# A change to a kernel

A Trainium2 kernel in raw Bass. Each change is traced through the code before it is run; then its result is given, and at the end why.

## The inputs

From the reference program:

~~~python
D_MODEL = 1024
BATCH = 1
SEQ = 512
DEPTH = 2
GRID_W = 64
CTX_LEN = 256
HEAD_DIM = 64
D_MIX = D_MODEL
A_HEADS = D_MIX // (2 * HEAD_DIM)
A_DIM = A_HEADS * HEAD_DIM
B_Q_HEADS = D_MIX // (2 * HEAD_DIM)
B_KV_HEADS = max(1, B_Q_HEADS // 4)
B_Q_DIM = B_Q_HEADS * HEAD_DIM
B_KV_DIM = B_KV_HEADS * HEAD_DIM
C_HEADS = D_MIX // HEAD_DIM
C_DIM = C_HEADS * HEAD_DIM
EVEN_SPLITS = (3 * A_DIM, A_DIM, A_HEADS, A_HEADS, A_HEADS, A_HEADS, B_Q_DIM, B_KV_DIM, B_KV_DIM)
IN_EVEN = sum(EVEN_SPLITS)
IN_ODD = 3 * C_DIM
SHORT_CONV = 3
DELTA_CHUNK = 64
Q_BLOCK = 128
NA_ROWS_MAX = 8
NA_COLS = 16
ROPE_THETA = 10000.0
N_EXPERTS = 16
EXPERT_FF = D_MODEL
EC_CAPACITY = 2
N_EVEN = (DEPTH + 1) // 2
N_ODD = DEPTH // 2
EPS = 1e-6
F32 = jnp.float32
kernel_name = 'hybrid_deltanet_gqa_natten_ecmoe_dit'
~~~

The reference program's inputs, by name, type and shape:

~~~text
x: float32 [1, 512, 1024]
c: float32 [1, 1024]
ctx: float32 [1, 256, 1024]
c_ctx: float32 [1024]
ada_w: float32 [2, 1024, 6144]
ada_b: float32 [2, 6144]
ln1_g: float32 [2, 1024]
ln2_g: float32 [2, 1024]
even_w_in: float32 [1, 1024, 2848]
even_conv_w: float32 [1, 3, 1536]
even_a_log: float32 [1, 2, 8]
even_dt_bias: float32 [1, 2, 8]
even_out_norm_g: float32 [1, 64]
even_q_norm_g: float32 [1, 64]
even_k_norm_g: float32 [1, 64]
even_w_out: float32 [1, 1024, 1024]
odd_w_in: float32 [1, 1024, 3072]
odd_rpb: float32 [1, 16, 15, 31]
odd_w_out: float32 [1, 1024, 1024]
router_w: float32 [2, 1024, 16]
expert_w_gate: float32 [2, 16, 1024, 1024]
expert_w_up: float32 [2, 16, 1024, 1024]
expert_w_down: float32 [2, 16, 1024, 1024]
final_norm_g: float32 [1024]
~~~

## The kernel

This version passes the check below. Parts that the changes do not touch are left out, as marked.

~~~python
from contextlib import ExitStack
import numpy as np
import concourse.bass as bass
from concourse import mybir
from concourse.alu_op_type import AluOpType as ALU
ACT = mybir.ActivationFunctionType
AX = mybir.AxisListType.X
F32 = mybir.dt.float32
P = 128
D = 1024
KT = D // P
CTX, LAT = 256, 512
TOK = CTX + LAT
CT, LT = CTX // P, LAT // P
NT = CT + LT
HD = 64
# ... lines 17 to 21 left out
RING = 8
# ... lines 23 to 30 left out
MODROWS = ((0, 1), (4, 3), (2, 5))
# ... lines 32 to 57 left out
        first = np.clip(qc - 8, 0, 48)
# ... lines 59 to 112 left out
def build(nc, t, out):
    ctx = ExitStack()
    with ctx:
# ... lines 116 to 119 left out
        ps = ctx.enter_context(nc.psum_tensor("ps", [P, 8, 512], F32))
        hs = sb("h", NT * D)
        H = hs[:, :].rearrange("p (t d) -> p t d", t=NT)
# ... lines 123 to 129 left out
        MOD = modT_t[:, :].rearrange("p (l v i k) -> p l v i k", l=2, v=2, i=6)
# ... lines 131 to 135 left out
        SCALE = scale_t[:, :].rearrange("p (l w v k) -> p l w v k", l=2, w=2, v=2)
# ... lines 137 to 142 left out
        def region(first, words, pattern=None, **kw):
            assert first + words <= WORK, (first, words, WORK)
            ap = work[:, first:first + words]
            return ap.rearrange(pattern, **kw) if pattern else ap
# ... lines 147 to 275 left out
        def norm_act(act, n, tiles, junk, ctx_too, w, A, ready, by_tile=False):
# ... lines 277 to 297 left out
            for k in range(KT):
                act.wait_ge(tr_ok, KT * runs + k + 1)
                nc.scalar.activation(A[:, k, 0:CTX], ps[:, 2 * (k % 2) + 1, 0:CTX], ACT.Identity,
                                     scale=SCALE[:, int(n[-1]), w, 1, k:k + 1], bias=MOD[:, int(n[-1]), 1, 3 * w, k:k + 1]) \
# ... lines 302 to 325 left out
        def norm_pe(pe, n, tiles, xn, ctx_too):
            runs, tiles0, ctx0 = before(n)
            pe.wait_ge(xn_ok, tiles0 + len(tiles))
            for k in range(KT):
# ... lines 330 to 333 left out
                for tt in tiles:
                    bank, col = (2 * (k % 2) + 1, tt * P) if tt < CT else (2 * (k % 2), (tt - CT) * P)
# ... lines 336 to 346 left out
        GB = region(15040, NT * 32, "p (t d w h) -> p t d w h", t=NT, d=2, w=2)
# ... lines 348 to 350 left out
        EG, EK, EGL, GLAST = small(3), small(4), small(5), small(6)
# ... lines 352 to 403 left out
        def first_turn_pe(pe, k):
# ... lines 405 to 410 left out
            for tt in range(NT):
                bank, col = (2 * (k % 2) + 1, tt * P) if tt < CT else (2 * (k % 2), (tt - CT) * P)
                tr = pe.transpose(ps[:, bank, col:col + P], XN[:, tt, cols(k)], IDENT)
            tr.then_inc(tr_ok, 1)
        def first_turned_act(act):
# ... lines 416 to 420 left out
            for k in range(KT):
                nc.scalar.activation(A[:, k, 0:CTX], A[:, k, 0:CTX], ACT.Identity,
                                     scale=SCALE[:, 0, 0, 1, k:k + 1], bias=MOD[:, 0, 1, 0, k:k + 1]).then_inc(ac_ok, 1)
# ... lines 424 to 486 left out
        def v4(ap):
            return ap.rearrange("p (t d h) -> p t d h", t=NT, d=2)
# ... lines 489 to 607 left out
        def gqa_pe(pe):
# ... lines 609 to 612 left out
            def scores(n):
# ... lines 614 to 622 left out
                for e, bank, first, width in parts:
                    col = 256 if (e, bank) == (1, 1) else 0
# ... lines 625 to 688 left out
        def gqa_dve(dve, step):
# ... lines 690 to 707 left out
            def inverse(tt):
# ... lines 709 to 775 left out
        QKVT = region(20900, NT * 3 * 512, "p (t n) -> p t n", t=NT)
# ... lines 777 to 797 left out
        def conv_pe(pe):
            def back(c):
# ... lines 800 to 806 left out
                for tt in range(NT):
                    bank, col = (b, (tt - CT) * P) if tt >= CT else (b + 1, tt * P)
# ... lines 809 to 825 left out
        def conv_act(act):
# ... lines 827 to 830 left out
            for c in range(CONV_TILES + 3):
# ... lines 832 to 851 left out
                if c in DECAYS_AT:
                    b = DECAYS_AT[c]
                    act.wait_ge(decay_in[b % 2], 32 * sum(len(batch) for batch in DECAYS[b % 2:b + 1:2]))
# ... lines 855 to 888 left out
        ORDER = [(0, 0), (1, 1), (1, 0), (0, 1), (2, 0), (5, 1), (3, 0), (4, 1), (4, 0), (3, 1), (5, 0), (2, 1)]
        RUNS = [(0, 4), (4, 6), (6, 12)]
        FIRST = 4
        def heads(first, n=P):
            return region(first, 8 * n, "p (h n) -> p h n", h=8)
        WX = ring_t[:, :].rearrange("p (s h n) -> p s h n", s=8, h=8)
        RMS = [region(0, 4096, "p (s h n) -> p s h n", s=4, h=8), WX[:, 4:8]]
        GTS = [H[:, 2:4, 0:512], H[:, 2:4, 0:512], region(19288, 1024, "p (t n) -> p t n", t=2)]
# ... lines 897 to 904 stand in the diff
        KTR = region(16200, NT * 512, "p (t q n) -> p t q n", t=NT, q=4)
# ... lines 906 to 913 stand in the diff
            return H[:, 2 + 2 * (tt % 2):4 + 2 * (tt % 2), 0:512]
        def RM(g):
            return RMS[g % 2]
        def EB(n):
            return EBS[n % 4]
        def attn(i, h):
            if i < FIRST:
                return H[:, 2 + 2 * (i % 2) + h // 4, h % 4 * P:(h % 4 + 1) * P]
            return ATB[:, i % 2, h, :]
        dn_qk, dn_zero = sem("dn_qk"), sem("dn_zero")
        row_land, tile_out = ([sem(f"{n}{b}") for b in range(4)] for n in ("row_land", "tile_out"))
        tile_in = [sem(f"tile_in{b}") for b in range(2)]
        (dn_e, dn_rb, dn_t, dn_kt, dn_qt, dn_rm, dn_eye, dn_v, dn_wd, dn_lp, dn_la, dn_ld, dn_cp, dn_cd, dn_ktl, dn_ok, dn_ra) = (
            sem("dn_" + n) for n in "e rb t kt qt rm eye v wd lp la ld cp cd ktl ok ra".split())
        GT_, V32_, G64_, VAB_ = range(4)
        def spilled(b, count):
            return 16 * (count + (2 * NT if b in (0, 3) else 0))
        def lp(stage, g, t_, d=1):
            return 12 * g + ((t_ + 1, 2 + t_ + 1)[stage] if stage < G64_ else 4 * (stage - 1) + 2 * t_ + d + 1)
        def lv(stage, g, t_):
# ... lines 934 to 939 stand in the diff
                done = [("rr", i)] if i == lo else []
                done += [("vn", i)] if ORDER[i][1] == 0 else []
# ... lines 942 to 949 stand in the diff
        def last_of(i):
            return i + 1 in [hi for _, hi in RUNS]
        def cp(what, i):
            first = 5 * i if first_of(i) else 5 * i - 2
            return {"ks": first + 1, "qs": first + 2, "x": 5 * i + 3, "sm": 5 * i + (4 if last_of(i) else 6),
                    "av": 5 * i + (5 if last_of(i) else 7)}[what]
        def cd(what, i):
            return VECTOR_COUNT[what, i]
        def ce(what, i):
            return 2 * 2 * NT + SCALAR_COUNT[what, i]
        def w_slots(g):
            return 4 if g == 2 else 0
        def w_slot(tt, d):
            g = [tt in pair for pair in GROUPS].index(True)
            return w_slots(g) + 2 * GROUPS[g].index(tt) + d
# ... lines 965 to 970 left out
        def dnorm_act(act):
            act.wait_ge(cv_outd, AK // P)
            act.wait_ge(cv_outa, AK // P)
            for tt in range(NT):
                if tt >= 2:
                    act.wait_ge(head_ss, NT + tt - 1)
                nc.scalar.activation(DJ(tt), QKVT[:, tt, 0:AK].rearrange("p (w n) -> p w n", w=2), ACT.Square).then_inc(head_sq, 1)
# ... lines 978 to 981 left out
        def dnorm_sums_dve(dve):
            for tt in range(NT):
                dve.wait_ge(head_sq, NT + tt + 1)
                nc.vector.tensor_reduce(DSS[:, 0, tt * 16:tt * 16 + 16].rearrange("p (w h) -> p w h", w=2),
                                        DJ(tt).rearrange("p w (h d) -> p w h d", d=HD), AX, ALU.add).then_inc(head_ss, 1)
# ... lines 987 to 1004 left out
        def packed(s):
            return H[:, 4 + s // 2, s % 2 * 256:s % 2 * 256 + 256].rearrange("p (h c) -> p h c", h=8)
        def gram_bank(t_, h):
            return 4 - 4 * t_ + 2 * (h % 2) + h // 4
# ... lines 1009 to 1031 stand in the diff
                for h in range(8):
                    r = slice(64 * (h % 2), 64 * (h % 2) + 64)
                    o = h // 2 % 2 * 256
                    mm = pe.matmul(ps[:, gram_bank(t_, h), o:o + 256], KTR[r, tt, h // 2, :], kq_both(tt, r, h // 2),
# ... lines 1036 to 1045 stand in the diff
            for t_ in range(2):
                for d in range(2):
                    s = 2 * t_ + d
                    for h in range(8):
                        for b in range(2):
                            a, c = slice(64 * b, 64 * b + 32), slice(64 * b + 32, 64 * b + 64)
                            o = d * 256 + h * 32
# ... lines 1053 to 1060 stand in the diff
                for d in range(2):
                    s = 2 * t_ + d
                    for h in range(8):
                        o = d * 256 + h * 32
                        for b in range(2):
                            a, c = slice(64 * b, 64 * b + 32), slice(64 * b + 32, 64 * b + 64)
                            gt, v = GT[c, t_, o:o + 32], VUP[c, 8 * s + h, :]
                            if d == 0 or b == 1:
                                mm = pe.matmul(ps[a, LBANK[t_][b], o:o + 32], gt, v, start=True, stop=True)
# ... lines 1070 to 1082 stand in the diff
                        low = t64[0:64, t_, h, :] if d == 0 else WX[0:64, w_slots(g) + s, h, 0:64]
# ... lines 1084 to 1091 stand in the diff
                        pe.wait_ge(dn_ld, lv2(G64_, t_))
                    else:
                        pe.wait_ge(dn_la, lv(G64_, g, t_))
                    for h in range(8):
                        gg = g64(g, s)[64:128, h, :]
                        if d == 0:
                            mm = pe.matmul(ps[0:64, LBANK[t_][d], h * 64:h * 64 + 64], gg,
                                           WX[64:128, w_slots(g) + s, h, 64:128], start=True, stop=True)
                        else:
# ... lines 1101 to 1108 stand in the diff
            else:
                pe.wait_ge(dn_e, ce("vn", i))
        def chunk_first_pe(pe, i):
            tt, d = ORDER[i]
            if i >= 2:
                pe.wait_ge(dn_cd, cd("s", i - 2))
                pe.wait_ge(dn_ok, i - 1)
            if i == RUNS[2][0] + 1:
                pe.wait_ge(yt_ok, 2)
            for q in range(4):
                mm = pe.matmul(ps[:, i % 2, q * P:(q + 1) * P], KTR[:, tt, q, :], S[:, d, q, :], start=True, stop=True)
            mm.then_inc(dn_cp, 1)
# ... lines 1121 to 1169 stand in the diff
                for b in range(4):
                    r = slice(32 * b, 32 * b + 32)
                    last = nc.scalar.copy(packed(s)[r], RM(g)[r, s, :, 32 * b:32 * b + 32])
            last.then_inc(dn_ra, 1)
        def decay_act(act, n):
# ... lines 1175 to 1178 left out
            last.then_inc(dn_e, 1)
        def decay_exp_act(act, n):
            act.wait_ge(dn_e, first_decay(n) + n + 1)
            nc.scalar.activation(DECAY(n), DECAY(n), ACT.Exp, scale=-1.0).then_inc(dn_e, 1)
        def turned_act(act, n):
# ... lines 1184 to 1197 stand in the diff
                act.wait_ge(dn_lp, lp(GT_, g, t_))
# ... lines 1199 to 1212 stand in the diff
                    nc.scalar.copy(w[64:96, 0, t_, :, 96:128], pair_psum(slice(64, 96), LBANK[t_][1], 0))
                    nc.scalar.copy(t64[64:96, t_, :, 32:64], pair_psum(slice(64, 96), LBANK[t_][1], 1))
                    nc.scalar.copy(w[96:128, 1, t_, :, 64:96], pair_psum(slice(96, 128), LBANK[t_][1], 1))
# ... lines 1216 to 1229 stand in the diff
                if g < 2:
                    act.wait_ge(dn_lp, lp(VAB_, g, t_, 1))
# ... lines 1232 to 1253 stand in the diff
            pack_act(act, 0)
            turned_act(act, 2)
# ... lines 1256 to 1274 stand in the diff
                chunk_act(act, i)
                if i == 9:
# ... lines 1277 to 1280 left out
        def prep_dve(dve, g, step):
            for t_ in range(2):
                dve.wait_ge(dn_t, 4 * g + t_ + 3)
                if t_ == 0:
                    dve.wait_ge(rm_in[g % 2], 64 * (g // 2 + 1) + (IN_B if g == 1 else 0))
                for s in (2 * t_, 2 * t_ + 1):
                    r = RM(g)[:, s].rearrange("p (b e) n -> p b e n", e=2)
                    nc.vector.tensor_tensor(r, gram_view(t_, 0), r, ALU.mult).then_inc(dn_rm, 1)
                for s in (2 * t_, 2 * t_ + 1):
                    n = 4 * g + s
                    dve.wait_ge(row_land[n % 4], 16 * (g + 1))
                    e = EB(n).rearrange("p (b e) n -> p b e n", e=2)
                    nc.vector.tensor_tensor(e, gram_view(t_, 1), e, ALU.mult).then_inc(dn_rm, 1)
        class Inverse:
            def __init__(self, dve, g, step):
                self.g, self.step, self.done = g, step, 0
# ... lines 1297 to 1303 stand in the diff
                    o = OUTER[:, 0:k * (j + 1)].rearrange("p (i c) -> p i c", i=k)
                    self.step(nc.vector.tensor_tensor(o, bc(NB[:, j + 1:32, j:j + 1], [P, k, j + 1]),
# ... lines 1306 to 1325 stand in the diff
                    nc.vector.tensor_scalar(GT[96:128, t_, :], ps[96:128, LBANK[t_][1], :], -1.0, None, ALU.mult) \
                        .then_inc(dn_ld, 1)
                elif stage == V32_:
                    nc.vector.tensor_copy(w[64:96, 0, t_, :, 96:128], pair_psum(slice(64, 96), LBANK[t_][1], 0))
                    nc.vector.tensor_copy(t64[64:96, t_, :, 32:64], pair_psum(slice(64, 96), LBANK[t_][1], 1))
                    nc.vector.tensor_copy(w[96:128, 1, t_, :, 64:96], pair_psum(slice(96, 128), LBANK[t_][1], 1)) \
                        .then_inc(dn_ld, 1)
                elif stage == G64_:
                    nc.vector.tensor_scalar(g64(g, 2 * t_ + 1)[64:128].rearrange("p h n -> p (h n)"),
                                            ps[64:128, LBANK[t_][1], :], -1.0, None, ALU.mult).then_inc(dn_ld, 1)
                else:
                    nc.vector.tensor_copy(w[64:128, 1, t_, :, 0:64],
                                          ps[64:128, LBANK[t_][1], :].rearrange("p (h n) -> p h n", h=8)).then_inc(dn_ld, 1)
        def col(v):
            return bc(v.unsqueeze(2), [P, 8, HD])
        def chunk_rest_dve(dve, i, step):
# ... lines 1342 to 1360 stand in the diff
            dve.wait_ge(dn_e, ce("decay", i))
# ... lines 1362 to 1381 stand in the diff
                chunk_new_dve(dve, i, step)
                if i + 1 < hi:
                    chunk_rest_dve(dve, i + 1, step)
                inverse.steps(between)
                chunk_end_dve(dve, i, step)
                if beside:
                    beside(i)
        def dn_dve(dve, step):
# ... lines 1390 to 1414 stand in the diff
                elif i == 9:
                    gated_sums(dve, 2)
                elif i == 10:
# ... lines 1418 to 1424 stand in the diff
            gated_sums(dve, 5)
            for n in (4, 5):
                gated_inverse(dve, step, n, n + 1)
# ... lines 1428 to 1434 stand in the diff
            first = flat[:, 0:32]
            nc.gpsimd.memset(bass.AP(first.tensor, first.offset, [first.ap[0], [33, 32]]), 1.0).then_inc(dn_eye, 1)
        def decay_pool(pool, n):
            tt, d = PREP[n]
            pool.wait_ge(dn_e, decays_to(n) + n + 1)
            if n >= 1:
                pool.wait_ge(tile_out[0], 16 * n)
            beta = GB[:, tt, d, 1, :].rearrange("p (t h) -> p t h", t=2)
            nc.gpsimd.tensor_tensor(BETA, DECAY(n), bc(beta.unsqueeze(3), [P, 2, 4, P]), ALU.mult).then_inc(dn_rb, 1)
# ... lines 1444 to 1451 stand in the diff
                r = slice(32 * b, 32 * b + 32)
                for d in range(2):
                    last = nc.gpsimd.tensor_copy(w[r, d, :, :, 32 * b:32 * b + 32], diag((VUP, VLO)[d], d)[r])
# ... lines 1455 to 1471 stand in the diff
                decay_pool(pool, n)
            pool.wait_ge(cv_c, CONV_TILES)
            nc.gpsimd.memset(S.rearrange("p d q n -> p (d q n)"), 0.0)
# ... lines 1475 to 1488 stand in the diff
            levels_pool(pool, 2)
            for i in range(6, 12):
                keys_pool(pool, i)
        yb_in = sem("yb_in")
        def grouped_turned(sp):
            sp.wait_ge(dn_lp, lp(VAB_, 2, 1, 1))
# ... lines 1495 to 1497 left out
            sp.wait_ge(dn_cp, cp("x", 5))
            stream_units(sp, U_OUT0, U_OUT0 + 1)
            stream_units(sp, U_OUT0 + 3, U_OUT0 + 4)
        def decays_in(sp, b):
            for n in DECAYS[b]:
                tt, d = PREP[n]
                for half in range(2):
                    first = 16 * d + 4 * half
# ... lines 1506 to 1525 left out
        def dn_sync(sp):
            def decay(n):
# ... lines 1528 to 1597 left out
        def gated_inverse(dve, step, lo, hi):
            dve.wait_ge(head_rt, 2 + hi - 1)
            step(nc.vector.reciprocal(OSS[:, 2, 8 * lo:8 * hi], OSS[:, 1, 8 * lo:8 * hi]))
        def gated_gain(dve, step, n):
            zs = ZS[:, YORDER[n], :].rearrange("p (h d) -> p h d", d=HD)
            step(nc.vector.tensor_tensor(zs, zs, bc(GO.unsqueeze(1), [P, 8, HD]), ALU.mult))
        def gated_scale(dve, step, n):
            tt = YORDER[n]
            o = YC[:, tt, 0:512].rearrange("p (h d) -> p h d", d=HD)
            step(nc.vector.tensor_tensor(o, o, bc(OSS[:, 2, sums_of(n)].unsqueeze(2), [P, 8, HD]), ALU.mult))
            nc.vector.tensor_tensor(YC[:, tt, 0:512], YC[:, tt, 0:512], ZS[:, tt, :], ALU.mult).then_inc(og_ok, 1)
        YBANK = [1, 3, 1, 3, 7, 4]
        def yt_pe(pe, n):
            pe.wait_ge(og_ok, n + 1)
            if n == 2:
                pe.wait_ge(dn_ok, len(ORDER))
            for k in range(4):
                tr = pe.transpose(ps[:, YBANK[n], k * P:(k + 1) * P], YC[:, YORDER[n], k * P:(k + 1) * P], IDENT)
            tr.then_inc(yt_tr, 1)
# ... lines 1617 to 1899 left out
        NPAIR = NE // 2
# ... lines 1901 to 2043 left out
        def landings(l, p, i, u0):
            n = 24 * p + i
            s = n % SLOTS[l]
            first = u0 // RING + 3 * NPAIR * l if s < 8 else 3 if s < 12 else 6
# ... lines 2048 to 2835 left out
~~~

## The check

Each version is built for the chip and then run in the instruction-level simulator with its race detector on. The run must end, and the outputs must be finite and agree with the reference within bounds. A version can fail by a data race, a semaphore race, a deadlock, NaN or inf, wrong values, a read of memory that it has not written, or a refusal by the build. The simulator fills memory that was never written with NaN and refuses most reads of bytes that still belong to an earlier tile.

## Change 1, to the kernel above

~~~diff
--- before.py
+++ after.py
@@ -897,8 +897,8 @@
         EBS = [heads(4096), heads(5120), heads(6144), heads(19288)]
         VLO = region(7168, 1024, "p (m n) -> p m n", m=32)
         NB = region(8192, 1024, "p (c r) -> p c r", c=32)
-        T64S = [H[:, first:first + 2, 0:512].rearrange("p t (h n) -> p t h n", h=8) for first in (0, 4)] + [
-            region(8192, 1024, "p (t h n) -> p t h n", t=2, h=8)]
+        T64S = [H[:, 0:2, 0:512].rearrange("p t (h n) -> p t h n", h=8)] + [
+            region(first, 1024, "p (t h n) -> p t h n", t=2, h=8) for first in (20900, 16200)]
         WB = region(9216, 1024, "p (i c) -> p i c", i=32)
         VUP = region(10240, 1024, "p (m n) -> p m n", m=32)
         OUTER = region(11264, 256)
@@ -906,8 +906,20 @@
         S = region(30504, 1024, "p (d q n) -> p d q n", d=2, q=4)
         DO = heads(31528, HD)
         ATB = region(5120, 2048, "p (b h n) -> p b h n", b=2, h=8)
-        RR, VN = heads(7168, HD), heads(7680, HD)
-        KTL = region(10240, 1024, "p (b h n) -> p b h n", b=2, h=8)
+        SECOND_TILE = 20900 + 3 * 512
+        def RR(i):
+            return heads(7168 if i < FIRST else SECOND_TILE, HD)
+        def VN(i):
+            return heads(7680 if i < FIRST else SECOND_TILE + 512, HD)
+        def KTL(i):
+            return heads(10240 + 512 * (i % 2) if i < FIRST else (SECOND_TILE + 1024, 20900 + 1024)[i % 2], HD)
+        ON_SCALAR = (0, 4)
+        def x_bank(i):
+            return i % 2 if i in range(*RUNS[1]) else 4
+        def sm_bank(i):
+            return 2 + i % 2 if i in range(*RUNS[1]) else 5
+        def av_bank(i):
+            return i % 2 if i in range(*RUNS[1]) else 6 + i % 2
         DSS = region(20312, 96 * 3, "p (w n) -> p w n", w=3)
         DSILU = region(20600, 1)
         def DJ(tt):
@@ -934,6 +946,8 @@
             return 8 * g + 2 * stage + t_ + 1
         def lv2(stage, t_):
             return 2 * stage + t_ + 1
+        def ktl_done(i):
+            return sum(k not in ON_SCALAR for k in range(i + 1))
         VECTOR_COUNT, SCALAR_COUNT = {}, {}
         for lo, hi in RUNS:
             for i in range(lo, hi):
@@ -942,8 +956,8 @@
                 done += [("rr", i + 1)] if i + 1 < hi else []
                 for key in done + [("s", i)]:
                     VECTOR_COUNT[key] = len(VECTOR_COUNT) + 1
-                for what in ("decay", "vn", "do"):
-                    if what != "vn" or ORDER[i][1] == 1:
+                for what in ("ktl", "decay", "vn", "do"):
+                    if i in ON_SCALAR if what == "ktl" else what != "vn" or ORDER[i][1] == 1:
                         SCALAR_COUNT[what, i] = len(SCALAR_COUNT) + 1
         def first_of(i):
             return i in [lo for lo, _ in RUNS]
@@ -1009,23 +1023,28 @@
         def gram_view(t_, w):
             g = ps[:, 4 - 4 * t_:8 - 4 * t_, :].rearrange("p (e b) (x w n) -> p (b x) e w n", e=2, x=2, w=2)
             return g[:, :, :, w, :]
+        def turn_banks(g, t_):
+            return (t_, 2 + t_) if g == 2 else (4 - 4 * t_, 5 - 4 * t_)
         def prep_pe(pe, g):
             if g == 0:
                 pe.wait_ge(cv_outd, CONV_TILES - 1)
                 pe.wait_ge(cv_outa, CONV_TILES - 1)
             elif g == 2:
-                pe.wait_ge(dn_ok, FIRST)
+                pe.wait_ge(dn_cd, cd("rr", FIRST - 1))
+                pe.wait_ge(dn_e, ce("do", FIRST - 1))
             for t_, tt in enumerate(GROUPS[g]):
                 pe.wait_ge(dn_qk, 2 * g + t_ + 1)
                 if g == 1:
                     pe.wait_ge(dn_rm, muls(0, 2 * t_ + 1))
                 for c in range(8):
-                    bank = gram_bank(t_, 0) + (1 if c < 4 else 0)
+                    bank = turn_banks(g, t_)[1 if c < 4 else 0]
                     tr = pe.transpose(ps[:, bank, c % 4 * P:(c % 4 + 1) * P], QKVT[:, tt, c * P:(c + 1) * P], IDENT)
                 tr.then_inc(dn_t, 1)
             for t_, tt in enumerate(GROUPS[g]):
                 pe.wait_ge(dn_kt, 2 * g + t_ + 1)
                 pe.wait_ge(dn_qt, 2 * g + t_ + 1)
+                if g == 2 and t_ == 0:
+                    pe.wait_ge(dn_ok, FIRST)
                 if g == 0:
                     pe.wait_ge(cv_outd, CONV_TILES)
                     pe.wait_ge(cv_outa, CONV_TILES)
@@ -1036,10 +1055,8 @@
                                    start=True, stop=True)
                 mm.then_inc(dn_t, 1)
         LBANK = [(4, 5), (6, 7)]
-        def levels_pe(pe, g, beside=None):
-            rm, t64, GT = RM(g), T64S[g], GTS[g]
-            if g == 2:
-                pe.wait_ge(dn_ok, RUNS[1][1])
+        def levels_first_pe(pe, g):
+            rm = RM(g)
             pe.wait_ge(dn_v, 3 * g + 2)
             if g < 2:
                 pe.wait_ge(dn_rm, muls(g + 1, 1))
@@ -1053,8 +1070,10 @@
                             mm = pe.matmul(ps[c, LBANK[t_][b], o:o + 32], rm[a, s, h, c], VLO[a, 8 * s + h, :],
                                            start=True, stop=True)
                 mm.then_inc(dn_lp, 1)
+        def levels_turned_pe(pe, g):
+            GT = GTS[g]
+            pe.wait_ge(dn_v, 3 * g + 3)
             for t_ in range(2):
-                n = 2 * g + t_
                 pe.wait_ge(dn_la, lv(GT_, g, t_))
                 if g == 2:
                     pe.wait_ge(dn_ld, lv2(GT_, t_))
@@ -1070,13 +1089,13 @@
                             if d == 1 or b == 0:
                                 mm = pe.matmul(ps[c, LBANK[t_][b], o:o + 32], v, gt, start=True, stop=True)
                 mm.then_inc(dn_lp, 1)
+        def levels_wide_pe(pe, g):
+            rm, t64 = RM(g), T64S[g]
             for t_ in range(2):
-                n = 2 * g + t_
                 pe.wait_ge(dn_la, lv(V32_, g, t_))
                 if g == 2:
                     pe.wait_ge(dn_ld, lv2(V32_, t_))
                 pe.wait_ge(dn_wd, g + 1)
-                pe.wait_ge(dn_v, 3 * g + 3)
                 for d in range(2):
                     s = 2 * t_ + d
                     for h in range(8):
@@ -1084,8 +1103,9 @@
                         mm = pe.matmul(ps[64:128, LBANK[t_][d], h * 64:h * 64 + 64], rm[0:64, s, h, 64:128], low,
                                        start=True, stop=True)
                     mm.then_inc(dn_lp, 1)
+        def levels_last_pe(pe, g):
+            t64 = T64S[g]
             for t_ in range(2):
-                n = 2 * g + t_
                 for d in range(2):
                     s = 2 * t_ + d
                     if g == 2 and d == 1:
@@ -1101,8 +1121,11 @@
                             mm = pe.matmul(ps[64:128, LBANK[t_][d], h * 64:h * 64 + 64], t64[64:128, t_, h, :], gg,
                                            start=True, stop=True)
                     mm.then_inc(dn_lp, 1)
-            if beside:
-                beside()
+        def levels_pe(pe, g):
+            levels_first_pe(pe, g)
+            levels_turned_pe(pe, g)
+            levels_wide_pe(pe, g)
+            levels_last_pe(pe, g)
         def new_values_pe(pe, i):
             if ORDER[i][1] == 0:
                 pe.wait_ge(dn_cd, cd("vn", i))
@@ -1121,49 +1144,70 @@
             for q in range(4):
                 mm = pe.matmul(ps[:, 2 + i % 2, q * P:(q + 1) * P], qtr(tt)[:, q, :], S[:, d, q, :], start=True, stop=True)
             mm.then_inc(dn_cp, 1)
+        def chunk_values_pe(pe, i):
+            tt, d = ORDER[i]
+            pe.wait_ge(dn_cd, cd("rr", i))
+            if i >= 1:
+                new_values_pe(pe, i - 1)
+            for h in range(8):
+                mm = pe.matmul(ps[:, x_bank(i), h * HD:(h + 1) * HD], WX[:, w_slot(tt, d), h, :], RR(i)[:, h, :],
+                               start=True, stop=True)
+            mm.then_inc(dn_cp, 1)
+        def chunk_state_pe(pe, i):
+            new_values_pe(pe, i)
+            if i in ON_SCALAR:
+                pe.wait_ge(dn_e, ce("ktl", i))
+            else:
+                pe.wait_ge(dn_ktl, ktl_done(i))
+            if i >= 1:
+                pe.wait_ge(dn_cd, cd("s", i - 1))
+            if i in range(*RUNS[1]):
+                pe.wait_ge(dn_e, ce("do", i))
+            for q in range(4):
+                mm = pe.matmul(ps[:, sm_bank(i), q * P:(q + 1) * P], KTL(i)[:, 2 * q:2 * q + 2, :].rearrange("p h n -> p (h n)"),
+                               VN(i)[:, 2 * q:2 * q + 2, :].rearrange("p h n -> p (h n)"), start=True, stop=True)
+            mm.then_inc(dn_cp, 1)
+            pe.wait_ge(tile_in[i % 2], 16 * (i // 2 + 1))
+            for h in range(8):
+                mm = pe.matmul(ps[:, av_bank(i), h * HD:(h + 1) * HD], attn(i, h), VN(i)[:, h, :], start=True, stop=True)
+            mm.then_inc(dn_cp, 1)
         def chunks_pe(pe, lo, hi):
-            g = RUNS.index((lo, hi))
-            pe.wait_ge(dn_la, lv(VAB_, g, 1))
-            if g == 2:
-                pe.wait_ge(dn_ld, lv2(VAB_, 1))
-            if g < 2:
-                pe.wait_ge(dn_rm, 8 * (g + 2))
-            chunk_first_pe(pe, lo)
             for i in range(lo, hi):
-                tt, d = ORDER[i]
-                pe.wait_ge(dn_cd, cd("rr", i))
-                if i >= 1:
-                    new_values_pe(pe, i - 1)
-                for h in range(8):
-                    mm = pe.matmul(ps[:, 4, h * HD:(h + 1) * HD], WX[:, w_slot(tt, d), h, :], RR[:, h, :],
-                                   start=True, stop=True)
-                mm.then_inc(dn_cp, 1)
+                chunk_values_pe(pe, i)
                 if i + 1 < hi:
                     chunk_first_pe(pe, i + 1)
-                new_values_pe(pe, i)
-                pe.wait_ge(dn_ktl, i + 1)
-                if i >= 1:
-                    pe.wait_ge(dn_cd, cd("s", i - 1))
-                for q in range(4):
-                    mm = pe.matmul(ps[:, 5, q * P:(q + 1) * P],
-                                   KTL[:, i % 2, 2 * q:2 * q + 2, :].rearrange("p h n -> p (h n)"),
-                                   VN[:, 2 * q:2 * q + 2, :].rearrange("p h n -> p (h n)"), start=True, stop=True)
-                mm.then_inc(dn_cp, 1)
-                pe.wait_ge(tile_in[i % 2], 16 * (i // 2 + 1))
-                for h in range(8):
-                    mm = pe.matmul(ps[:, 6 + i % 2, h * HD:(h + 1) * HD], attn(i, h), VN[:, h, :],
-                                   start=True, stop=True)
-                mm.then_inc(dn_cp, 1)
+                chunk_state_pe(pe, i)
         def dn_pe(pe):
             prep_pe(pe, 0)
             prep_pe(pe, 1)
             levels_pe(pe, 0)
-            chunks_pe(pe, *RUNS[0])
+            pe.wait_ge(dn_la, lv(VAB_, 0, 1))
+            pe.wait_ge(dn_rm, 8 * 2)
+            lo, hi = RUNS[0]
+            chunk_first_pe(pe, lo)
+            chunks_pe(pe, lo, hi)
             prep_pe(pe, 2)
             levels_pe(pe, 1)
-            chunks_pe(pe, *RUNS[1])
-            levels_pe(pe, 2, lambda: [yt_pe(pe, n) for n in range(2)])
-            chunks_pe(pe, *RUNS[2])
+            pe.wait_ge(dn_la, lv(VAB_, 1, 1))
+            pe.wait_ge(dn_rm, 8 * 3)
+            lo, hi = RUNS[1]
+            chunk_first_pe(pe, lo)
+            chunk_values_pe(pe, lo)
+            chunk_first_pe(pe, lo + 1)
+            levels_first_pe(pe, 2)
+            chunk_state_pe(pe, lo)
+            levels_turned_pe(pe, 2)
+            chunk_values_pe(pe, lo + 1)
+            levels_wide_pe(pe, 2)
+            chunk_state_pe(pe, lo + 1)
+            lo, hi = RUNS[2]
+            chunk_first_pe(pe, lo)
+            levels_last_pe(pe, 2)
+            for n in range(2):
+                yt_pe(pe, n)
+            pe.wait_ge(dn_la, lv(VAB_, 2, 1))
+            pe.wait_ge(dn_ld, lv2(VAB_, 1))
+            chunks_pe(pe, lo, hi)
         def pack_act(act, g):
             for s in range(4):
                 act.wait_ge(dn_rm, muls(g, s) - 2)
@@ -1184,14 +1228,14 @@
             g, t_ = n // 2, n % 2
             tt = GROUPS[g][t_]
             act.wait_ge(dn_t, 4 * g + t_ + 1)
-            nc.scalar.copy(KTR[:, tt].rearrange("p q n -> p (q n)"), ps[:, gram_bank(t_, 0), :]).then_inc(dn_kt, 1)
-            nc.scalar.copy(QKVT[:, tt, 0:512], ps[:, gram_bank(t_, 0) + 1, :]).then_inc(dn_qt, 1)
+            nc.scalar.copy(KTR[:, tt].rearrange("p q n -> p (q n)"), ps[:, turn_banks(g, t_)[0], :]).then_inc(dn_kt, 1)
+            nc.scalar.copy(QKVT[:, tt, 0:512], ps[:, turn_banks(g, t_)[1], :]).then_inc(dn_qt, 1)
         def pair_psum(rows, bank, d):
             return ps[rows, bank, d * 256:d * 256 + 256].rearrange("p (h n) -> p h n", h=8)
         def diag(v, s):
             return v.rearrange("p (t d h) n -> p d t h n", t=2, d=2)[:, s]
-        def levels_act(act, g):
-            t64, GT = T64S[g], GTS[g]
+        def levels_turned_act(act, g):
+            GT = GTS[g]
             if g == 2:
                 act.wait_ge(tile_out[3], spilled(3, 3))
             for t_ in range(2):
@@ -1199,14 +1243,19 @@
                 if g < 2:
                     nc.scalar.activation(GT[96:128, t_, :], ps[96:128, LBANK[t_][1], :], ACT.Copy, scale=-1.0)
                 nc.scalar.activation(GT[32:64, t_, :], ps[32:64, LBANK[t_][0], :], ACT.Copy, scale=-1.0).then_inc(dn_la, 1)
-            act.wait_ge(dn_v, 3 * g + (3 if g == 1 else 2))
-            w = WX[:, w_slots(g):w_slots(g) + 4].rearrange("p (t d) h n -> p d t h n", d=2)
+        def levels_blocks_act(act, g):
+            t64 = T64S[g]
+            act.wait_ge(dn_v, 3 * g + 3)
+            act.wait_ge(dn_zero, 2 + g if g > 0 else 1)
             for b in range(2):
                 r = slice(32 * b, 32 * b + 32)
                 nc.scalar.copy(t64[r, :, :, 32 * b:32 * b + 32], diag(VLO, 0)[r])
                 r = slice(64 + 32 * b, 96 + 32 * b)
                 nc.scalar.copy(t64[r, :, :, 32 * b:32 * b + 32], diag(VUP, 1)[r])
-            act.wait_ge(dn_zero, g // 2 + 1)
+        def levels_wide_act(act, g):
+            t64 = T64S[g]
+            w = WX[:, w_slots(g):w_slots(g) + 4].rearrange("p (t d) h n -> p d t h n", d=2)
+            act.wait_ge(dn_zero, (2, 2, 5)[g])
             for t_ in range(2):
                 act.wait_ge(dn_lp, lp(V32_, g, t_))
                 if g < 2:
@@ -1216,14 +1265,19 @@
                 nc.scalar.copy(w[0:32, 0, t_, :, 32:64], pair_psum(slice(0, 32), LBANK[t_][0], 0))
                 nc.scalar.copy(t64[32:64, t_, :, 0:32], pair_psum(slice(32, 64), LBANK[t_][0], 0))
                 nc.scalar.copy(w[32:64, 1, t_, :, 0:32], pair_psum(slice(32, 64), LBANK[t_][0], 1)).then_inc(dn_la, 1)
+        def levels_products_act(act, g):
             if g == 1:
                 act.wait_ge(tile_out[0], spilled(0, 3))
+            elif g == 0:
+                act.wait_ge(dn_v, 4)
             for t_ in range(2):
                 for d in range(2 if g < 2 else 1):
                     act.wait_ge(dn_lp, lp(G64_, g, t_, d))
                     last = nc.scalar.activation(g64(g, 2 * t_ + d)[64:128].rearrange("p h n -> p (h n)"),
                                                 ps[64:128, LBANK[t_][d], :], ACT.Copy, scale=-1.0)
                 last.then_inc(dn_la, 1)
+        def levels_last_act(act, g):
+            w = WX[:, w_slots(g):w_slots(g) + 4].rearrange("p (t d) h n -> p d t h n", d=2)
             for t_ in range(2):
                 act.wait_ge(dn_lp, lp(VAB_, g, t_, 0))
                 last = nc.scalar.copy(w[0:64, 0, t_, :, 64:128], ps[0:64, LBANK[t_][0], :].rearrange("p (h n) -> p h n", h=8))
@@ -1232,22 +1286,41 @@
                     last = nc.scalar.copy(w[64:128, 1, t_, :, 0:64],
                                           ps[64:128, LBANK[t_][1], :].rearrange("p (h n) -> p h n", h=8))
                 last.then_inc(dn_la, 1)
-        def chunk_act(act, i):
+        def levels_act(act, g):
+            levels_turned_act(act, g)
+            levels_blocks_act(act, g)
+            levels_wide_act(act, g)
+            levels_products_act(act, g)
+            levels_last_act(act, g)
+        def chunk_keys_act(act, i):
+            tt, d = ORDER[i]
+            k = QKVT[:, tt, 512:1024].rearrange("p (h n) -> p h n", h=8)
+            for h in range(8):
+                last = nc.scalar.activation(KTL(i)[:, h, :], k[:, h, :], ACT.Copy, scale=v4(EK)[:, tt, d, h:h + 1])
+            last.then_inc(dn_e, 1)
+        def chunk_decay_act(act, i):
             tt, d = ORDER[i]
             act.wait_ge(dn_cp, cp("qs", i))
             for h in range(8):
                 r = slice(64 * (h % 2), 64 * (h % 2) + 64)
                 last = nc.scalar.activation(S[r, d, h // 2, r], S[r, d, h // 2, r], ACT.Copy, scale=v4(EGL)[r, tt, d, h:h + 1])
             last.then_inc(dn_e, 1)
-            if d == 1:
+        def chunk_values_act(act, i):
+            if ORDER[i][1] == 1:
                 act.wait_ge(dn_cp, cp("x", i))
-                nc.scalar.copy(VN, ps[:, 4, :].rearrange("p (h n) -> p h n", h=8)).then_inc(dn_e, 1)
+                nc.scalar.copy(VN(i), ps[:, x_bank(i), :].rearrange("p (h n) -> p h n", h=8)).then_inc(dn_e, 1)
+        def chunk_out_act(act, i):
+            tt, d = ORDER[i]
             if i >= 1:
                 act.wait_ge(dn_ok, i)
             for h in range(8):
                 last = nc.scalar.activation(DO[:, h, :], ps[:, 2 + i % 2, h * HD:(h + 1) * HD], ACT.Copy,
                                             scale=v4(EG)[:, tt, d, h:h + 1])
             last.then_inc(dn_e, 1)
+        def chunk_act(act, i):
+            chunk_decay_act(act, i)
+            chunk_values_act(act, i)
+            chunk_out_act(act, i)
         def dn_act(act):
             turned_act(act, 0)
             turned_act(act, 1)
@@ -1256,19 +1329,29 @@
             turned_act(act, 3)
             pack_act(act, 1)
             levels_act(act, 0)
+            chunk_keys_act(act, RUNS[0][0])
             for i in range(*RUNS[0]):
                 chunk_act(act, i)
             turned_act(act, 4)
             turned_act(act, 5)
             pack_act(act, 2)
             levels_act(act, 1)
-            for i in range(*RUNS[1]):
-                chunk_act(act, i)
-            act.wait_ge(dn_v, 8)
+            lo = RUNS[1][0]
+            act.wait_ge(dn_cd, cd("rr", lo - 1))
+            act.wait_ge(dn_cp, cp("qs", lo - 1))
+            chunk_keys_act(act, lo)
+            chunk_act(act, lo)
+            chunk_decay_act(act, lo + 1)
+            levels_turned_act(act, 2)
+            levels_blocks_act(act, 2)
+            levels_wide_act(act, 2)
+            chunk_values_act(act, lo + 1)
+            chunk_out_act(act, lo + 1)
+            levels_products_act(act, 2)
             for n in range(2):
                 gated_square(act, n)
             gated_roots(act, 0, 2)
-            levels_act(act, 2)
+            levels_last_act(act, 2)
             yt_act(act, 0)
             yt_act(act, 1)
             for i in range(*RUNS[2]):
@@ -1297,7 +1380,8 @@
                 dve.wait_ge(dn_ra, g + 1)
                 dve.wait_ge(dn_eye, 2 * (g + 1))
                 blocks = H[:, 4:6, 0:512].rearrange("p t (m c) -> p c t m", c=32)
-                step(nc.vector.transpose(NB.rearrange("p c (t m) -> p c t m", t=2), blocks))
+                nc.vector.transpose(NB.rearrange("p c (t m) -> p c t m", t=2), blocks).then_inc(dn_v, 1)
+                dve.wait_ge(dn_v, 3 * g + 1)
             def steps(self, count):
                 for j in range(self.done, min(self.done + count, 31)):
                     k = 31 - j
@@ -1306,20 +1390,21 @@
                                                       bc(WB[:, j:j + 1, 0:j + 1], [P, k, j + 1]), ALU.mult))
                     self.step(nc.vector.tensor_tensor(WB[:, j + 1:32, 0:j + 1], WB[:, j + 1:32, 0:j + 1], o, ALU.subtract))
                     self.done = j + 1
+            def lower(self):
+                nc.vector.transpose(VLO.rearrange("p m c -> p c m"), WB.rearrange("p i c -> p c i")).then_inc(dn_v, 1)
+            def upper(self):
+                nc.vector.transpose(VUP.rearrange("p m i -> p i m"), WB).then_inc(dn_v, 1)
             def end(self):
                 self.steps(31)
-                nc.vector.transpose(VLO.rearrange("p m c -> p c m"), WB.rearrange("p i c -> p c i")).then_inc(dn_v, 1)
-                nc.vector.transpose(VUP.rearrange("p m i -> p i m"), WB).then_inc(dn_v, 1)
-        def levels_zero_dve(dve, g):
-            nc.vector.memset(T64S[g][0:32, :, :, 32:64], 0.0)
-            nc.vector.memset(T64S[g][96:128, :, :, 0:32], 0.0).then_inc(dn_v, 1)
+                self.lower()
+                self.upper()
         def levels_dve(dve, stage):
             g, t64, GT = 2, T64S[2], GTS[2]
             if stage == GT_:
                 dve.wait_ge(tile_out[3], spilled(3, 3))
             w = WX[:, w_slots(g):w_slots(g) + 4].rearrange("p (t d) h n -> p d t h n", d=2)
             if stage == V32_:
-                dve.wait_ge(dn_zero, g // 2 + 1)
+                dve.wait_ge(dn_zero, 5)
             for t_ in range(2):
                 dve.wait_ge(dn_lp, lp(stage, g, t_))
                 if stage == GT_:
@@ -1342,19 +1427,19 @@
             tt, d = ORDER[i]
             v = QKVT[:, tt, AK:AK + 512].rearrange("p (h n) -> p h n", h=8)
             dve.wait_ge(dn_cp, cp("ks", i))
-            step(nc.vector.tensor_tensor(RR, ps[:, i % 2, :].rearrange("p (h n) -> p h n", h=8), col(v4(EG)[:, tt, d, :]),
+            step(nc.vector.tensor_tensor(RR(i), ps[:, i % 2, :].rearrange("p (h n) -> p h n", h=8), col(v4(EG)[:, tt, d, :]),
                                          ALU.mult))
-            last = nc.vector.tensor_tensor(RR, v, RR, ALU.subtract)
+            last = nc.vector.tensor_tensor(RR(i), v, RR(i), ALU.subtract)
             if d == 1:
                 step(last)
-                last = nc.vector.tensor_tensor(RR, RR, col(GB[:, tt, d, 1, :]), ALU.mult)
+                last = nc.vector.tensor_tensor(RR(i), RR(i), col(GB[:, tt, d, 1, :]), ALU.mult)
             last.then_inc(dn_cd, 1)
         def chunk_new_dve(dve, i, step):
             tt, d = ORDER[i]
             dve.wait_ge(dn_cp, cp("x", i))
             if d == 0:
-                x = ps[:, 4, :].rearrange("p (h n) -> p h n", h=8)
-                nc.vector.tensor_tensor(VN, x, col(GB[:, tt, d, 1, :]), ALU.mult).then_inc(dn_cd, 1)
+                x = ps[:, x_bank(i), :].rearrange("p (h n) -> p h n", h=8)
+                nc.vector.tensor_tensor(VN(i), x, col(GB[:, tt, d, 1, :]), ALU.mult).then_inc(dn_cd, 1)
         def chunk_end_dve(dve, i, step):
             tt, d = ORDER[i]
             dve.wait_ge(dn_cp, cp("sm", i))
@@ -1362,20 +1447,19 @@
             for par in range(2):
                 r = slice(64 * par, 64 * par + 64)
                 last = nc.vector.tensor_tensor(S[r, d, :, r], S[r, d, :, r],
-                                               ps[r, 5, :].rearrange("p (q n) -> p q n", q=4)[:, :, r], ALU.add)
+                                               ps[r, sm_bank(i), :].rearrange("p (q n) -> p q n", q=4)[:, :, r], ALU.add)
             last.then_inc(dn_cd, 1)
             dve.wait_ge(dn_e, ce("do", i))
             dve.wait_ge(dn_cp, cp("av", i))
             o = YC[:, tt, 0:512]
             flat = DO.rearrange("p h n -> p (h n)")
             if tt not in [a for a, _ in ORDER[:i]]:
-                nc.vector.tensor_tensor(o, ps[:, 6 + i % 2, :], flat, ALU.add).then_inc(dn_ok, 1)
+                nc.vector.tensor_tensor(o, ps[:, av_bank(i), :], flat, ALU.add).then_inc(dn_ok, 1)
             else:
-                step(nc.vector.tensor_tensor(flat, ps[:, 6 + i % 2, :], flat, ALU.add))
+                step(nc.vector.tensor_tensor(flat, ps[:, av_bank(i), :], flat, ALU.add))
                 nc.vector.tensor_tensor(o, flat, o, ALU.add).then_inc(dn_ok, 1)
         def chunks_dve(dve, run, step, inverse, between, beside=None):
             lo, hi = RUNS[run]
-            dve.wait_ge(dn_la, lv(VAB_, run, 1))
             chunk_rest_dve(dve, lo, step)
             for i in range(lo, hi):
                 inverse.steps(between)
@@ -1390,25 +1474,38 @@
             prep_dve(dve, 0, step)
             inverse = Inverse(dve, 0, step)
             inverse.end()
-            for g in range(2):
-                prep_dve(dve, g + 1, step)
-                inverse = Inverse(dve, g + 1, step)
-                levels_zero_dve(dve, g)
-                inverse.steps(24 if g == 0 else 27)
-                chunks_dve(dve, g, step, inverse, 1)
-                inverse.end()
-            levels_zero_dve(dve, 2)
+            prep_dve(dve, 1, step)
+            inverse = Inverse(dve, 1, step)
+            inverse.steps(24)
+            dve.wait_ge(dn_la, lv(VAB_, 0, 1))
+            chunks_dve(dve, 0, step, inverse, 1)
+            inverse.end()
+            prep_dve(dve, 2, step)
+            inverse = Inverse(dve, 2, step)
+            inverse.steps(27)
+            dve.wait_ge(dn_la, lv(VAB_, 1, 1))
+            lo = RUNS[1][0]
+            chunk_rest_dve(dve, lo, step)
+            inverse.steps(31)
+            inverse.lower()
+            chunk_new_dve(dve, lo, step)
+            inverse.upper()
+            chunk_rest_dve(dve, lo + 1, step)
+            levels_dve(dve, GT_)
+            chunk_end_dve(dve, lo, step)
+            levels_dve(dve, V32_)
+            chunk_new_dve(dve, lo + 1, step)
+            for n in range(4):
+                gated_gain(dve, step, n)
+            levels_dve(dve, G64_)
             gated_sums(dve, 0)
             gated_sums(dve, 1)
-            for stage in range(4):
-                levels_dve(dve, stage)
-                if stage < 2:
-                    if stage == 0:
-                        gated_inverse(dve, step, 0, 2)
-                    gated_gain(dve, step, stage)
-                    gated_scale(dve, step, stage)
-                else:
-                    gated_gain(dve, step, stage)
+            chunk_end_dve(dve, lo + 1, step)
+            gated_inverse(dve, step, 0, 2)
+            for n in range(2):
+                gated_scale(dve, step, n)
+            chunk_rest_dve(dve, RUNS[2][0], step)
+            levels_dve(dve, VAB_)
             def beside(i):
                 if i < 8:
                     gated_gain(dve, step, i - 2)
@@ -1418,7 +1515,13 @@
                     gated_inverse(dve, step, 2, 3)
                     gated_scale(dve, step, 2)
                     gated_sums(dve, 3)
-            chunks_dve(dve, 2, step, inverse, 0, beside)
+            lo, hi = RUNS[2]
+            for i in range(lo, hi):
+                chunk_new_dve(dve, i, step)
+                if i + 1 < hi:
+                    chunk_rest_dve(dve, i + 1, step)
+                chunk_end_dve(dve, i, step)
+                beside(i)
             gated_inverse(dve, step, 3, 4)
             gated_scale(dve, step, 3)
             gated_sums(dve, 4)
@@ -1428,7 +1531,7 @@
                 gated_scale(dve, step, n)
         def eye_pool(pool, g):
             if g > 0:
-                pool.wait_ge(dn_v, 3 * g - 1)
+                pool.wait_ge(dn_v, 3 * g)
             nc.gpsimd.memset(WB.rearrange("p i c -> p (i c)"), 0.0).then_inc(dn_eye, 1)
             pool.wait_ge(dn_eye, 2 * g + 1)
             flat = WB.rearrange("p i c -> p (i c)")
@@ -1444,8 +1547,8 @@
             mask = AMASK[:, d, :].unsqueeze(1).unsqueeze(1)
             nc.gpsimd.tensor_tensor(DECAY(n), DECAY(n), bc(mask, [P, 2, 4, P]), ALU.mult).then_inc(dn_rb, 1)
         def levels_pool(pool, g):
-            pool.wait_ge(dn_v, 3 * g + 2)
-            pool.wait_ge(dn_zero, g // 2 + 1)
+            pool.wait_ge(dn_v, 3 * g + 3)
+            pool.wait_ge(dn_zero, (2, 2, 5)[g])
             pool.wait_ge(dn_eye, 2 * min(g + 2, 3))
             w = WX[:, w_slots(g):w_slots(g) + 4].rearrange("p (t d) h n -> p d t h n", d=2)
             for b in range(4):
@@ -1455,17 +1558,21 @@
             last.then_inc(dn_wd, 1)
         def keys_pool(pool, i):
             tt, d = ORDER[i]
-            if first_of(i):
-                g = [lo for lo, _ in RUNS].index(i)
-                pool.wait_ge(dn_la, lv(VAB_, g, 1))
-                if g == 2:
-                    pool.wait_ge(dn_ld, lv2(VAB_, 1))
+            if i == 1:
+                pool.wait_ge(dn_la, lv(VAB_, 0, 1))
+            elif i == RUNS[1][0] + 1:
+                pool.wait_ge(dn_cd, cd("rr", RUNS[0][1] - 1))
+                pool.wait_ge(dn_wd, 2)
+            elif i == RUNS[2][0]:
+                pool.wait_ge(dn_wd, 3)
             if i >= 2:
                 pool.wait_ge(dn_cp, cp("sm", i - 2))
             k = QKVT[:, tt, 512:1024].rearrange("p (h n) -> p h n", h=8)
-            nc.gpsimd.tensor_tensor(KTL[:, i % 2], k, col(v4(EK)[:, tt, d, :]), ALU.mult).then_inc(dn_ktl, 1)
+            nc.gpsimd.tensor_tensor(KTL(i), k, col(v4(EK)[:, tt, d, :]), ALU.mult).then_inc(dn_ktl, 1)
         def zero_pool(first):
             nc.gpsimd.memset(ring_t[:, first * 1024:(first + 4) * 1024], 0.0).then_inc(dn_zero, 1)
+        def blocks_zero_pool(g):
+            nc.gpsimd.memset(T64S[g], 0.0).then_inc(dn_zero, 1)
         def dn_pool(pool):
             pool.wait_ge(masks_in, 32)
             for n in range(2 * NT):
@@ -1475,14 +1582,18 @@
             pool.wait_ge(cv_tr, CONV_TILES)
             pool.wait_ge(tile_out[3], 16 * 2 * NT)
             eye_pool(pool, 0)
+            blocks_zero_pool(0)
             zero_pool(0)
             eye_pool(pool, 1)
             levels_pool(pool, 0)
-            for i in range(4):
+            for i in range(1, 4):
                 keys_pool(pool, i)
+            pool.wait_ge(dn_cp, cp("qs", 3))
+            pool.wait_ge(dn_ktl, ktl_done(3))
+            blocks_zero_pool(1)
+            blocks_zero_pool(2)
             eye_pool(pool, 2)
             levels_pool(pool, 1)
-            keys_pool(pool, 4)
             keys_pool(pool, 5)
             pool.wait_ge(dn_lp, lp(G64_, 1, 1, 1))
             zero_pool(4)
~~~

### Trace

1. Inventory of the diff, in order.
 - T64S[1] moves to words 20900..21924 and T64S[2] to 16200..17224.
 - RR, VN and KTL become functions of i: old places for i<4, QKVT tiles 0 and 1 after that. Bank functions x_bank, sm_bank and av_bank and the tuple ON_SCALAR appear.
 - `ktl_done` and a "ktl" key in SCALAR_COUNT are added.
 - turn_banks moves group 2's transposes to banks 0..3, and prep_pe(2) gets new waits.
 - levels_pe, levels_act and chunks_pe are split, and dn_pe interleaves run 1 with group 2's levels.
 - dn_act, dn_dve and dn_pool are reordered. dn_v now counts the NB transpose, VLO and VUP. dn_zero counts five memsets.

2. dn_v. Group g increments 3g+1 (NB transpose), 3g+2 (`lower`), 3g+3 (`upper`). `levels_first_pe` waits 3g+2 and reads VLO. `levels_turned_pe` waits 3g+3 and reads VUP. The blocks on ScalarE and `levels_pool` wait 3g+3. `eye_pool` waits 3g, the VUP of group g-1 and so the last read of WB. All meet the right increment.

3. dn_zero. Pool order is blocks 0 (1), ring 0..3 (2), blocks 1 (3), blocks 2 (4), ring 4..7 (5). `2 + g if g > 0 else 1` gives 1, 3, 4, and `(2, 2, 5)` is right for the ring. Ring 4..7 is RM(1); its memset waits `lp(G64_, 1, 1, 1)`, raised after levels_wide_pe(1), the last read of rm. The numbers hold.

4. dn_cp. Run 0: ks0=1, qs0=2, x0=3, ks1=4, qs1=5, sm0=6, av0=7, up to av3=20. Run 1 as issued: first(4) 21, 22; values(4) 23; first(5) 24, 25; state(4) 26, 27; values(5) 28; state(5) 29, 30. cp gives x4=23, ks5=24, sm4=26, x5=28, sm5=29, av5=30. Run 2 opens with 31, 32. No count shifts.

5. dn_cd and dn_e. VectorE issues rr4, vn4, rr5, s4, s5, rr6, the order of VECTOR_COUNT. ScalarE issues ktl4, decay4, do4, decay5, vn5, do5, and the conditional expression counts "ktl" only for i in (0, 4). dn_ktl is raised by Pool for 1, 2, 3, 5, 6..., and ktl_done(5)=4 agrees.

6. Do the new homes overlap live data? QKVT tile 0 is 20900..22436 and tile 1 is 22436..23972. T64S[1] covers q and k of tile 0; its memset waits qs(3)=15 and dn_ktl 3. Tile 0 is used by i=0 and i=3 only; qs(3) is its last q read, keys_pool(3) its last k read, and ScalarE's key read for i=0 precedes sm0=6. T64S[2] covers KTR tiles 0 and 1, last read by ks3=14. These close.

7. RR(4) covers tile 1's q and is written after ks4=21, past qs2. VN(4) covers tile 1's k, read by keys 1 and 2, and is written after x4. KTL(4) covers tile 1's v; ScalarE waits `cd("rr", lo - 1)`, the last v read. KTL(5) is 21924..22436, tile 0's v; Pool waits the same rr3. Run 2 uses tiles 3, 4, 5, 2, so nothing returns to tiles 0 or 1.

8. Does KTL(0) on ScalarE overwrite VUP while Pool still copies it? It follows levels_act(0). That needed levels_wide_pe(0), which waits `dn_wd, g + 1`, so Pool's copies are over and PE's VUP reads are finished.

9. VLO and VUP of group 2 are written while run 1 is open. Run 1 no longer keeps RR or KTL at 7168 or 10240. Group 1's readers finished before `dn_la, lv(VAB_, 1, 1)`, which VectorE waits. VN(3) and RR(3) at 7168 were consumed before chunk_end(3). Safe.

10. PSUM. prep_pe(2) writes banks 0..3 after rr3 (ks banks) and do3 (qs banks). Its grams for t_=0 in 4..7 wait dn_ok 4; those for t_=1 in 0..3 wait both turned copies. chunk_first(4) waits dn_rm 24, so the grams are read. In run 1, x4 reuses bank 0 after rr4; sm4 reuses bank 2 after `ce("do", i)`; av4 reuses bank 0 after vn4. i=5 does so in banks 1 and 3. chunk_first(6) waits s4 and dn_ok 5. The Trainium skill warns that two engines in one bank and quadrant collide; each hand-over here has a wait.

11. Levels of group 2 use banks 4..7 beside run 1's 0..3. They start after VAB(1) is evacuated, by the dn_la wait before chunk_first(4). yt_pe 0 and 1 use banks 1 and 3, held by av5 and sm5; og_ok comes from gated_scale, placed after chunk_end(5) on VectorE, and chunk_first(7) waits yt_ok 2. x6 in bank 4 waits `dn_la` and `dn_ld` of VAB. No collision remains.

12. Deadlock? PE: first4, values4, first5, levels_first(2), state4, turned, values5, wide, state5, first6, last, yt. VectorE: rr4, lower, vn4, upper, rr5, GT, end4, V32, new5, G64, sums, end5, inverse, scales, rr6, VAB. levels_first needs lower, which needs only rr4 and the steps. state4 needs do4 and vn4, both earlier. Turned needs ScalarE's GT, after decay5 (qs5). Wide needs V32 on both engines, dn_zero 5 and dn_wd 3; Pool reaches these after keys 5, which needs sm3. ScalarE's do5 needs end4. The roots need sums 0 and 1, which VectorE issues before end5. No cycle.

13. The removed waits. `act.wait_ge(dn_v, 8)` before gated_square is covered by dn_v 9 in levels_blocks_act(2). The zeroing that ordered group 0's products is replaced by `dn_v, 4`. `if beside` goes, and yt_pe is issued directly.

14. The early memset of H[:, 0:2] by Pool: could an earlier user remain? Pool has waited cv_c, cv_tr and the first 12 tile_out[3] spills. DJ uses H[:, 2:6]. The placement of BETA, g64 and the load waits in dn_sync are left out, so nothing is concluded from them.

15. Weighing: counts, banks and aliases all close. The riskiest new access is the blocks_zero_pool(1) memset over QKVT tile 0, closed by `pool.wait_ge(dn_cp, cp("qs", 3))` with `dn_ktl`. Residual doubt sits in the unprinted lines of H and dn_sync. The forecast is a pass.

Verdict before the run: it passes the check (chance of passing: 74 in 100).

### Result

The version passed the check. It also gave the right result on a Trainium2 chip.

## Why change 1 passed

A near version failed with a data race:

~~~text
RaceCondition: Serialization hazard (Pool instruction with Q7 core 0 reading SBUF partitions 32-47 then Pool instruction with Q7 core 2 reading SBUF partitions 32-47): the earlier instruction is Pool instruction #58 and engine Pool is only synchronized with Pool instructions through #54 when the current instruction issues; two Q7 cores both reading, or both writing, the same 16 SBUF partitions at the same time can corrupt data and hang the Pool engine (seen on trn2 hardware). Make the Pool engine wait for the earlier instruction's completion before it issues the current one.
Earlier instruction:
[cut]
~~~

From that version to this one (the hunks that bear on the fault; 8 others are left out):

~~~diff
--- before.py
+++ after.py
@@ -1557,4 +1563,7 @@
             elif i == RUNS[1][0] + 1:
                 pool.wait_ge(dn_cd, cd("rr", RUNS[0][1] - 1))
+                pool.wait_ge(dn_wd, 2)
+            elif i == RUNS[2][0]:
+                pool.wait_ge(dn_wd, 3)
             if i >= 2:
                 pool.wait_ge(dn_cp, cp("sm", i - 2))
~~~

The easiest place to break is Pool's hand-over from `levels_pool` to `keys_pool`. `levels_pool` copies `[r]` with `r = slice(32 * b, 32 * b + 32)`; counted from the start partition, b = 1 makes Q7 core 0 read partitions 32-47. `keys_pool` then reads `k` from partition 0, so core 2 reads 32-47. That is the core pair in the message, whose rule is that Pool must wait for the earlier instruction's completion. The Trainium skill's GPSIMD page likewise says that consecutive Pool instructions are not a barrier between cores.

Before change 1, `pool.wait_ge(dn_la, lv(VAB_, g, 1))` covered this: PE reaches those results only after `pe.wait_ge(dn_wd, g + 1)`. Change 1 keeps that wait for i = 1 and drops it for runs 1 and 2. What remains, rr3 and `cp("sm", i - 2)`, does not follow the copies. The new `pool.wait_ge(dn_wd, 2)` before keys 5 and `pool.wait_ge(dn_wd, 3)` before keys 6 do, as `dn_wd` is raised by the last copy.

In the printed hunk the near version lacks these two waits and the `elif` that holds the second; the 8 other hunks in which it differs are not printed. Its #58 is likely a b = 1 copy; the printed part does not fix whether keys 5 or keys 6 was refused. Adding only one of the waits: not run.

The trace in hindsight. The forecast was right. On recount, `cp` gives x4 = 23, sm4 = 26, sm5 = 29 and av5 = 30, `ktl_done(5)` is 4, and `(2, 2, 5)` fits the five memsets.

Steps 4, 5, 10 and 12 carried the pass, but the trace missed the risk that broke the near version. Steps 1 and 7 pass over the new `dn_wd` waits in `keys_pool`. Step 12 names `dn_wd` 3 for PE alone and gives keys 5 as needing sm3, without `dn_wd` 2. Step 15 ranks a memset as riskiest.

Step 13's group 0 products rest on the unprinted `g64`. Step 14 leaves `dn_sync` open; the simulator pass and the right result on the chip found no fault there.

To carry over. When a change removes or swaps a wait between two Pool instructions whose operands start at different partitions, map each Q7 core from each start partition and require a wait on the first instruction's completion wherever two cores meet on the same 16 partitions.
